# A change to a kernel

A Trainium2 kernel in raw Bass. Each change is traced through the code before it is run; then its result is given, and at the end why.

## The inputs

From the reference program:

~~~python
D_MODEL = 1024
BATCH = 1
SEQ = 1024
DEPTH = 2
D_MIX = D_MODEL
HEAD_DIM = 64
D_M = D_MIX // 4
M_HEADS = D_M // HEAD_DIM
M_CHUNK = 64
D_A = D_MIX // 4
A_HEADS = D_A // HEAD_DIM
IDX_HEADS = 4
IDX_DIM = 64
TOPK_MAX = 256
Q_BLOCK = 128
D_S = D_MIX // 2
S_HEADS = D_S // HEAD_DIM
S_GROUPS = 2
S_STATE = 128
S_CONV = 4
S_CHUNK = 64
CONV_DIM = D_S + 2 * S_GROUPS * S_STATE
ROPE_THETA = 500000.0
ROPE_DIM = HEAD_DIM // 4
D_FF = -(-8 * D_MODEL // (3 * 256)) * 256
EPS = 1e-6
N_IN = (4 * D_M + 2 * M_HEADS) + (3 * D_A + IDX_HEADS * IDX_DIM + IDX_DIM + IDX_HEADS) + (D_S + CONV_DIM + S_HEADS)
kernel_name = "hymba_style_mlstm_dsa_ssd_hybrid"
_drawn_inputs = setup_inputs
def setup_inputs(seed: int = 0) -> dict:
    key = jax.random.key(seed)
    ks = jax.random.split(key, 18)
    f32 = jnp.float32
    nrm = lambda k, shape, s: jax.random.normal(k, shape, f32) * s
    x = jax.random.normal(ks[0], (BATCH, SEQ, D_MODEL), f32)
    positions = jnp.broadcast_to(jnp.arange(SEQ, dtype=jnp.int32), (BATCH, SEQ))
    norm_w = 1.0 + nrm(ks[1], (DEPTH, 4, D_MODEL), 0.02)
    w_in = nrm(ks[2], (DEPTH, D_MODEL, N_IN), D_MODEL ** -0.5)
    i_bias = nrm(ks[3], (DEPTH, M_HEADS), 0.1)
    f_bias = jax.random.uniform(ks[4], (DEPTH, M_HEADS), f32, 3.0, 6.0)
    mlstm_gate_bias = jnp.concatenate([i_bias, f_bias], axis=-1)
    mlstm_norm_w = 1.0 + nrm(ks[5], (DEPTH, D_M), 0.02)
    conv_w = nrm(ks[6], (DEPTH, S_CONV, CONV_DIM), S_CONV ** -0.5)
    conv_b = nrm(ks[7], (DEPTH, CONV_DIM), 0.02)
    dt0 = jnp.exp(jax.random.uniform(ks[8], (DEPTH, S_HEADS), f32, math.log(1e-3), math.log(1e-1)))
    dt_bias = dt0 + jnp.log(-jnp.expm1(-dt0))
    a_log = jnp.log(jax.random.uniform(ks[9], (DEPTH, S_HEADS), f32, 1.0, 16.0))
    d_skip = 1.0 + nrm(ks[10], (DEPTH, S_HEADS), 0.1)
    ssd_norm_w = 1.0 + nrm(ks[11], (DEPTH, D_S), 0.02)
    w_out = nrm(ks[12], (DEPTH, D_MIX, D_MODEL), D_MIX ** -0.5)
    w_gate = nrm(ks[13], (DEPTH, D_MODEL, D_FF), D_MODEL ** -0.5)
    w_up = nrm(ks[14], (DEPTH, D_MODEL, D_FF), D_MODEL ** -0.5)
    w_down = nrm(ks[15], (DEPTH, D_FF, D_MODEL), D_FF ** -0.5)
    return {"x": x, "positions": positions, "norm_w": norm_w, "w_in": w_in,
            "mlstm_gate_bias": mlstm_gate_bias, "mlstm_norm_w": mlstm_norm_w,
            "conv_w": conv_w, "conv_b": conv_b, "dt_bias": dt_bias, "a_log": a_log,
            "d_skip": d_skip, "ssd_norm_w": ssd_norm_w, "w_out": w_out,
            "w_gate": w_gate, "w_up": w_up, "w_down": w_down}
def setup_inputs(seed=0):
    import zlib
    import numpy as np
    out = dict(_drawn_inputs(seed))
    spreads = {}
    factors = {}
    for name, (base, spread) in spreads.items():
        noise = np.random.default_rng([zlib.crc32(name.encode()), seed]).standard_normal(out[name].shape)
        drawn = base * np.exp(spread * noise) if base else spread * noise
        out[name] = __import__('jax').numpy.asarray(drawn.astype(out[name].dtype))
    for name, factor in factors.items():
        out[name] = (out[name] * factor).astype(out[name].dtype)
    return out
~~~

## The kernel

This version passes the check below. Parts that the changes do not touch are left out, as marked.

~~~python
from contextlib import ExitStack
import numpy as np
import concourse.bass as bass
from concourse import mybir
F32 = mybir.dt.float32
F32R = mybir.dt.float32r
I32 = mybir.dt.int32
ACT = mybir.ActivationFunctionType
ALU = mybir.AluOpType
AX = mybir.AxisListType
P = 128
D = 1024
S = 1024
# ... lines 14 to 19 stand in the diff
AH = 4
SH = 8
SG = 2
DFF = 2816
FB = DFF // 256
TOPK = 256
EPS = 1e-6
# ... lines 27 to 37 left out
U_XBC, U_SZ, U_MQ, U_MK, U_MV, U_MO = 10, 18, 22, 24, 26, 28
# ... lines 39 to 45 left out
W_X, W_B, W_C, W_Z, W_MQ, W_MK, W_MV, W_MO = 0, 4, 6, 8, 12, 14, 16, 18
NW = 20
N_WOUT = KT
N_UNITS = N_PROJ + N_WOUT + 6 * FB
K_ID, K_TRI, K_NEG, K_ROT, K_SEL, K_PAIR, K_RST, K_FRQ = 0, 128, 256, 384, 512, 1536, 1792, 2816
N_CONST = 2817
class Signal:
    def __init__(self, sem, per_layer):
        self.sem, self.per_layer = sem, per_layer
# ... lines 55 to 78 left out
def build(nc, x, positions, norm_w, w_in, gate_b, m_norm_w, conv_w, conv_b, dt_bias, a_log, d_skip, s_norm_w,
          w_out, w_gate, w_up, w_down, table, out):
    rot = nc.dram_tensor("rot_scratch", [2, P, S], F32).ap()
    spill = nc.dram_tensor("proj_scratch", [NW, P, S], F32).ap()
    xmid = nc.dram_tensor("xmid_scratch", [S, D], F32).ap()
    ctx = ExitStack()
    with ctx:
        def sb(name, shape, dt=F32, stack=ctx):
            return stack.enter_context(nc.sbuf_tensor(name, shape, dt))
        def sig(name, per_layer):
            return Signal(ctx.enter_context(nc.semaphore(name)), per_layer)
        ps = ctx.enter_context(nc.psum_tensor("ps", [P, 8, HALF], F32))
        act_hi = sb("act_hi", [P, KT, S], F32R)
        act_lo = sb("act_lo", [P, KT, S], F32R)
# ... lines 93 to 95 left out
        cst = sb("cst", [P, N_CONST])
        ident = cst[:, K_ID:K_ID + P]
        nrow = [sb(f"nrow{s}", [P, D]) for s in range(2)]
        small = sb("small", [P, 64])
        dskip = sb("dskip", [P, SH])
        mnw = sb("mnw", [P, MH * HD])
        snw = sb("snw", [P, SH * HD])
        mix_mem = ExitStack()
        def mb(name, shape, dt=F32):
# ... lines 105 to 116 stand in the diff
        decm = mb("decm", [P, 2, NT])
        decs = mb("decs", [P, SH, NT])
        convc = mb("convc", [P, KT, 8])
# ... lines 120 to 125 stand in the diff
        iq = ab("iq", [P, 2, S])
        smr = ab("smr", [P, S])
        cosf = ab("cosf", [P, S])
        sinf = ab("sinf", [P, S])
        tap = [ab(f"tap{k}", [P, S]) for k in range(4)]
        max8 = ab("max8", [P, 8])
        bcol = ab("bcol", [P, 4])
        cwr = ab("cwr", [8, KT * P])
        a_mem.close()
# ... lines 135 to 143 stand in the diff
        xw = bb("xw", [P, SH, HD])
        wk = bb("wk", [P, MH, HD])
        y = bb("y", [P, SH, HD])
        nd = bb("nd", [P, MH, HD + 1])
        catr = bb("catr", [P, 768])
        catf = bb("catf", [P, 2, P])
        cmem = bb("cmem", [P, 2, 2, HD + 1])
        smem = bb("smem", [P, SH, HD])
# ... lines 152 to 212 left out
        def passed(sp):
            sp.sem_inc(sp_go, 1)
# ... lines 215 to 225 left out
        def tiles(ap):
            return ap.rearrange("p (k n) -> p k n", n=P)
# ... lines 228 to 266 left out
        L = ctx.enter_context(nc.Fori(0, DEPTH))
# ... lines 268 to 273 left out
        heads = lambda a, n: a.rearrange("p (h n) -> p h n", n=n)
        lg, pt, oatt = [iq[:, 0], iq[:, 1]], [ik, smr], [cosf[:, 0:AH * HD], cosf[:, AH * HD:2 * AH * HD]]
        mx, nb, sm_, rs = 32, 36, 40, 48
# ... lines 277 to 289 left out
        with nc.Block() as block:
# ... lines 291 to 340 left out
                def lo(u):
                    pool.wait_ge(*w_hi(L, u + 1))
                    src = smw[:, :, :].rearrange("p k n -> p (k n)") if u == 0 else raw[u % 2][:, :]
                    pool.tensor_tensor(wlo[u % 2][:, :], src, whi[u % 2][:, :].bitcast(F32), ALU.subtract)\
                        .then_inc(w_lo.sem, 1)
# ... lines 346 to 371 left out
                def hi(u):
                    if u == 0:
                        act.wait_ge(*sm_in(L, 64))
                        src = smw[:, :, :].rearrange("p k n -> p (k n)")
                    else:
                        act.wait_ge(*raw_in[u % 2](L, raw_wait(u)))
                        src = raw[u % 2][:, :]
                    if u >= 2:
                        act.wait_ge(*pj(L, u - 1))
                    act.activation(whi[u % 2][:, :], src, ACT.Copy).then_inc(w_hi.sem, 1)
# ... lines 382 to 672 left out
            def _(v):
# ... lines 674 to 745 left out
                for c in range(NT):
                    sc = score[:, sbase[c]:sbase[c] + width[c]]
                    for h in range(AH):
# ... lines 749 to 753 left out
                        else:
                            v.wait_ge(*acc(L, m))
                            v.scalar_tensor_tensor(out=sc, in0=src, scalar=iwc[:, c, h:h + 1], in1=sc,
                                                   op0=ALU.mult, op1=ALU.add).then_inc(acc.sem, 1)
                for c in range(NT):
                    diag = score[:, sbase[c] + c * P:sbase[c] + width[c]]
                    v.wait_ge(*acc(L, (c + 1) * AH))
                    v.tensor_tensor(diag, diag, cst[:, K_NEG:K_NEG + P], ALU.add).then_inc(masked.sem, 1)
                v.wait_ge(*masked(L, NT))
                for c in range(2):
# ... lines 764 to 766 left out
                    v.tensor_copy(n[:, c * P:], cst[:, K_NEG:K_NEG + P]).then_inc(c_clear.sem, 1)
                v.wait_ge(*c_clear(L, 4))
                def maximum(m):
# ... lines 770 to 776 left out
                    v.tensor_tensor_reduce(lg[m % 2][:, 0:width[c]], unit_psum(m)[:, 0:width[c]],
                                           score[:, sbase[c]:sbase[c] + width[c]], 1.0, -3.4e38, ALU.add, ALU.max,
                                           small[:, mx + m % 2:mx + m % 2 + 1]).then_inc(c_max.sem, 1)
# ... lines 780 to 782 left out
                def rows_out(c):
                    v.wait_ge(*c_pv(L, AH * (c + 1)))
                    if c >= 2:
                        v.wait_ge(*c_cat(L, c - 1))
                    v.reciprocal(small[:, rs:rs + AH], small[:, sm_ + AH * (c % 2):sm_ + AH * (c % 2) + AH]).then_inc(c_out.sem, 1)
# ... lines 788 to 791 left out
                def lo_rows(c):
                    v.wait_ge(*c_hi(L, c + 1))
                    v.tensor_tensor(act_lo[:, 2:4, c * P:(c + 1) * P], ps[:, 6 + c % 2, 256:512].rearrange("p (k n) -> p k n", n=P),
                                    act_hi[:, 2:4, c * P:(c + 1) * P].bitcast(F32), ALU.subtract).then_inc(c_lo.sem, 1)
# ... lines 796 to 805 left out
                v.memset(small[:, 60:61], 0.0)
                for c in range(2, NT):
                    sc = score[:, sbase[c]:sbase[c] + width[c]]
# ... lines 809 to 811 left out
                    for i in range(parts):
                        with v.Fori(rounds * i // parts, rounds * (i + 1) // parts) as r:
# ... lines 814 to 816 left out
                            v.drain()
                        if i < len(pairs):
                            attend(pairs[i])
                    v.tensor_scalar(sc, sc, TAKEN, NEG, ALU.not_equal, ALU.mult).then_inc(selected.sem, 1)
                for m in range(ATT_B, N_PAIRS):
# ... lines 822 to 829 stand in the diff
        weighted = sig("weighted", 4 * NT)
        m_arg_ps = sig("m_arg_ps", NT)
        m_qk = sig("m_qk", NT)
        s_arg_ps = sig("s_arg_ps", NT)
        s_bc = sig("s_bc", NT)
        m_inter = sig("m_inter", NT)
        s_inter = sig("s_inter", NT)
        m_arg = sig("m_arg", NT)
        s_arg = sig("s_arg", NT)
        m_exp = sig("m_exp", NT)
        s_exp = sig("s_exp", NT)
        m_tri = sig("m_tri", NT)
        s_tri = sig("s_tri", NT)
        m_p = sig("m_p", NT)
        s_p = sig("s_p", NT)
        m_num = sig("m_num", NT)
        s_y = sig("s_y", NT)
        m_upd = sig("m_upd", NT)
# ... lines 848 to 854 stand in the diff
        cat_hi = sig("cat_hi", 2 * NT)
        cat_lo = sig("cat_lo", NT)
        bank = lambda i: ps[:, i, :]
        M_SS, M_RS, S_SS, S_RS = 32, 36, 40, 44
        DEN = 48
        with nc.Block() as block:
# ... lines 861 to 1084 stand in the diff
        x_out = [sig(f"x_out{s}", 16 * NT // 2) for s in range(2)]
        d_mm = sig("d_mm", NT)
        d_s1 = sig("d_s1", 3 * NT)
        d_mix = sig("d_mix", NT)
        d_x = sig("d_x", NT)
        d_s2 = sig("d_s2", 3 * NT)
# ... lines 1091 to 1097 left out
        def stats(act, done, at_count, src, junk, s):
            act.activation(junk, src, ACT.Square, accum_out=small[:, s:s + 1]).then_inc(done.sem, 1)
            act.wait_ge(*done(L, at_count + 1))
            act.activation(small[:, s + 1:s + 2], small[:, s:s + 1], ACT.Ln, bias=EPS, scale=1.0 / D).then_inc(done.sem, 1)
            act.wait_ge(*done(L, at_count + 2))
            act.activation(small[:, s + 2:s + 3], small[:, s + 1:s + 2], ACT.Exp, scale=-0.5).then_inc(done.sem, 1)
        with nc.Block() as block:
            @block.sync
            def _(sp):
# ... lines 1107 to 1118 left out
                sp.dma_start(nrow[0][:, :], row(L, norm_w)[:, 1].broadcast_to([P, D])).then_inc(d_par.sem, 16)
                sp.dma_start(nrow[1][:, :], row(L, norm_w)[:, 2].broadcast_to([P, D])).then_inc(d_par.sem, 16)
# ... lines 1121 to 1133 left out
            def _(pool):
                for k in range(KT):
                    u = U_WO + k
                    pool.wait_ge(*w_hi(L, u + 1))
                    pool.tensor_tensor(wolo[:, k], raw[u % 2][:, :], wohi[:, k].bitcast(F32), ALU.subtract).then_inc(w_lo.sem, 1)
            @block.tensor
            def _(pe):
                def mix(t):
# ... lines 1142 to 1145 left out
                    rows = slice(t * P, (t + 1) * P)
# ... lines 1147 to 1166 left out
            def _(act):
# ... lines 1168 to 1172 left out
                def hi(t):
                    act.wait_ge(*d_turn(L, t + 1))
                    act.activation(act_hi[:, :, t * P:(t + 1) * P], tiles(turn_bank(t)), ACT.Copy).then_inc(d_hi.sem, 1)
# ... lines 1176 to 1188 left out
                def lo(t):
                    v.wait_ge(*d_hi(L, t + 1))
                    v.tensor_tensor(act_lo[:, :, t * P:(t + 1) * P], tiles(turn_bank(t)),
                                    act_hi[:, :, t * P:(t + 1) * P].bitcast(F32), ALU.subtract).then_inc(d_lo.sem, 1)
# ... lines 1193 to 1293 left out
                def gate(b, j):
                    act.wait_ge(*pj(L, N_PROJ + 4 * b + 2 * j + 1))
                    if not (isinstance(b, int) and b == 0 and j == 0):
                        act.wait_ge(*hidden(L, 2 * b + j))
                    act.activation(sg[:, :], unit_psum(0), ACT.Silu).then_inc(silu.sem, 1)
# ... lines 1299 to 1414 left out
~~~

## The check

Each version is built for the chip and then run in the instruction-level simulator with its race detector on. The run must end, and the outputs must be finite and agree with the reference within bounds. A version can fail by a data race, a semaphore race, a deadlock, NaN or inf, wrong values, a read of memory that it has not written, or a refusal by the build. The simulator fills memory that was never written with NaN and refuses most reads of bytes that still belong to an earlier tile.

## Change 1, to the kernel above

~~~diff
--- before.py
+++ after.py
@@ -14,6 +14,8 @@
 DEPTH = 2
 KT = D // P
 NT = S // P
+PLACES = 3
+assert (NT - 2) % PLACES == 0
 HALF = 512
 HD = 64
 MH = 4
@@ -105,12 +107,8 @@
             return sb(name, shape, dt, mix_mem)
         width = [(c + 1) * P for c in range(NT)]
         sbase = [sum(width[:c]) for c in range(NT)]
-        score = mb("score", [P, sum(width)])
-        ak = mb("ak", [P, 2, S])
-        aq = mb("aq", [P, 2, S])
         mrow = mb("mrow", [P, S])
         arow = mb("arow", [P, S])
-        avr = mb("avr", [P, NT, AH * HD])
         gcol = mb("gcol", [P, NT, 4, MH])
         scol = mb("scol", [P, NT, 4, SH])
         iwc = mb("iwc", [P, NT, AH])
@@ -120,6 +118,10 @@
         a_mem = ExitStack()
         def ab(name, shape, dt=F32):
             return sb(name, shape, dt, a_mem)
+        score = ab("score", [P, sum(width)])
+        ak = ab("ak", [P, 2, S])
+        aq = ab("aq", [P, 2, S])
+        avr = ab("avr", [P, NT, AH * HD])
         smw = ab("smw", [P, KT, P])
         stage = [ab(f"stage{s}", [P, 3 + S]) for s in range(2)]
         ik = ab("ik", [P, S])
@@ -135,9 +137,9 @@
         b_mem = ExitStack()
         def bb(name, shape, dt=F32):
             return sb(name, shape, dt, b_mem)
-        wc = [bb(f"wc{s}", [P, NW, P]) for s in range(2)]
-        rw = bb("rw", [P, 12, P])
-        vaug = bb("vaug", [P, MH, HD + 1])
+        wc = [bb(f"wc{s}", [P, NW, P]) for s in range(PLACES)]
+        rw = [bb(f"rw{s}", [P, 12, P]) for s in range(PLACES)]
+        vaug = [bb(f"vaug{s}", [P, MH, HD + 1]) for s in range(PLACES)]
         pm = bb("pm", [P, MH, P])
         pss = bb("pss", [P, SH, P])
         xdt = bb("xdt", [P, SH, HD])
@@ -822,8 +824,8 @@
                     attend(m)
                 rows_out(NT - 1)
                 lo_rows(NT - 1)
-        chunk_in = [sig(f"chunk_in{s}", 16 * NT // 2) for s in range(2)]
-        b_clear = sig("b_clear", 3)
+        chunk_in = [sig(f"chunk_in{s}", 16 * len(range(s, NT, PLACES))) for s in range(PLACES)]
+        b_clear = sig("b_clear", PLACES + 2)
         chunk_done = sig("chunk_done", NT + 1)
         turned = sig("turned", 4 * NT)
         rowed = sig("rowed", 4 * NT)
@@ -848,7 +850,8 @@
         s_upd = sig("s_upd", NT)
         m_state = sig("m_state", 4 * NT)
         s_state = sig("s_state", 2 * NT)
-        m_v = sig("m_v", 11 * NT)
+        m_v = sig("m_v", 10 * NT)
+        gated = sig("gated", NT)
         s_v = sig("s_v", 8 * NT)
         b_stat = sig("b_stat", 4 * NT)
         cat_ps = sig("cat_ps", 2 * NT)
@@ -861,224 +864,297 @@
             @block.sync
             def _(sp):
                 by_token = spill.rearrange("j p t -> p j t")
-                for s in range(2):
-                    sp.dma_start(wc[s][:, :, :], by_token[:, :, s * P:(s + 1) * P]).then_inc(chunk_in[s].sem, 16)
-                with sp.Fori(1, NT // 2) as i:
-                    for s in range(2):
-                        c = 2 * i + s
-                        sp.wait_ge(*chunk_done(L, c))
-                        passed(sp)
-                        sp.dma_start(wc[s][:, :, :], by_token[:, :, bass.ds(c * P, P)]).then_inc(chunk_in[s].sem, 16)
+                for c in range(NT):
+                    if c >= PLACES:
+                        sp.wait_ge(*chunk_done(L, c - PLACES + 2))
+                    sp.dma_start(wc[c % PLACES][:, :, :], by_token[:, :, c * P:(c + 1) * P]).then_inc(chunk_in[c % PLACES].sem, 16)
+            def pipeline(engine, step, last):
+                step(0, 0, 0)
+                with engine.Fori(0, (NT - 2) // PLACES) as i:
+                    for k in range(PLACES):
+                        step(PLACES * i + k + 1, (k + 1) % PLACES, i + (k + 1) // PLACES)
+                step(NT - 1, (NT - 1) % PLACES, (NT - 1) // PLACES)
+                last()
             @block.gpsimd
             def _(pool):
-                pool.memset(vaug[:, :, HD:HD + 1], 1.0).then_inc(b_clear.sem, 1)
+                for s in range(PLACES):
+                    pool.memset(vaug[s][:, :, HD:HD + 1], 1.0).then_inc(b_clear.sem, 1)
                 pool.memset(cmem[:, :, :, :], 0.0).then_inc(b_clear.sem, 1)
                 pool.memset(smem[:, :, :], 0.0).then_inc(b_clear.sem, 1)
                 tri = cst[:, K_TRI:K_TRI + P].rearrange("p (o n) -> p o n", o=1)
-                with pool.Fori(0, NT) as c:
-                    of = lambda t, q, n, w: t[:, bass.ds(c, 1), q, :].rearrange("p o (h e) -> p (o h) e", e=1)\
-                        .broadcast_to([P, n, w])
+                def step(c, s, n):
+                    first = isinstance(c, int) and c == 0
+                    if isinstance(c, int):
+                        of = lambda t, q, n, w: t[:, c:c + 1, q, :].rearrange("p o (h e) -> p (o h) e", e=1)\
+                            .broadcast_to([P, n, w])
+                    else:
+                        of = lambda t, q, n, w: t[:, bass.ds(c, 1), q, :].rearrange("p o (h e) -> p (o h) e", e=1)\
+                            .broadcast_to([P, n, w])
                     pool.wait_ge(*rowed(L, 4 * c + 2))
-                    mk = rw[:, 6:8, :].rearrange("p a b -> p (a b)")
+                    if not first:
+                        pool.wait_ge(*m_upd(L, c))
+                    mk = rw[s][:, 6:8, :].rearrange("p a b -> p (a b)")
                     pool.tensor_tensor(wk[:, :, :], heads(mk, HD), of(gcol, 2, MH, HD), ALU.mult).then_inc(weighted.sem, 1)
-                    xr = heads(rw[:, 0:4, :].rearrange("p a b -> p (a b)"), HD)
+                    xr = heads(rw[s][:, 0:4, :].rearrange("p a b -> p (a b)"), HD)
+                    if not first:
+                        pool.wait_ge(*s_y(L, c))
                     pool.tensor_tensor(xdt[:, :, :], xr, of(scol, 3, SH, HD), ALU.mult).then_inc(weighted.sem, 1)
                     pool.wait_ge(*m_exp(L, c + 1))
                     pool.tensor_tensor(pm[:, :, :], pm[:, :, :], tri.broadcast_to([P, MH, P]), ALU.mult).then_inc(m_tri.sem, 1)
                     pool.wait_ge(*s_exp(L, c + 1))
                     pool.tensor_tensor(pss[:, :, :], pss[:, :, :], tri.broadcast_to([P, SH, P]), ALU.mult).then_inc(s_tri.sem, 1)
+                    if not first:
+                        pool.wait_ge(*s_upd(L, c))
                     pool.tensor_tensor(xw[:, :, :], xr, of(scol, 2, SH, HD), ALU.mult).then_inc(weighted.sem, 1)
                     pool.wait_ge(*weighted(L, 4 * c + 3))
                     pool.tensor_tensor(xr, xr, dskip[:, :].rearrange("p (h e) -> p h e", e=1).broadcast_to([P, SH, HD]),
                                        ALU.mult).then_inc(weighted.sem, 1)
+                pipeline(pool, step, lambda: None)
             @block.tensor
             def _(pe):
-                with pe.Fori(0, NT // 2) as i2:
-                    for s in range(2):
-                        c = 2 * i2 + s
-                        w = wc[s]
-                        now = bass.ds(c * P, P)
-                        pe.wait_ge(*chunk_in[s](L, 16 * (i2 + 1)))
-                        pe.wait_ge(*b_clear(L, 3))
-                        pe.wait_ge(*chunk_done(L, c + 1))
-                        for b, js in enumerate(((0, 1, 2, 3), (4, 5, W_MK, W_MK + 1), (8, 9, 10, 11), (W_MV, W_MV + 1))):
-                            for i, j in enumerate(js):
-                                mm = pe.transpose(bank(b)[:, i * P:(i + 1) * P], w[:, j], ident)
-                            mm.then_inc(turned.sem, 1)
-                        for h in range(MH):
-                            mm = pe.matmul(bank(5)[:, h * P:(h + 1) * P], cst[0:MH, K_SEL + P * h:K_SEL + P * (h + 1)],
-                                           mrow[0:MH, now], start=True, stop=True)
-                        mm.then_inc(m_arg_ps.sem, 1)
-                        for h in range(MH):
-                            q = slice(HD * (h % 2), HD * (h % 2) + HD)
-                            mm = pe.matmul(bank(4 + 3 * (h % 2))[:, (h // 2) * P:(h // 2 + 1) * P], w[q, W_MK + h // 2], w[q, W_MQ + h // 2],
-                                           start=True, stop=True)
-                        mm.then_inc(m_qk.sem, 1)
-                        for g in range(SG):
-                            mm = pe.matmul(bank(6)[:, g * P:(g + 1) * P], w[:, W_B + g], w[:, W_C + g], start=True, stop=True)
-                        mm.then_inc(s_bc.sem, 1)
-                        pe.wait_ge(*rowed(L, 4 * c + 2))
-                        for h in range(SH):
-                            mm = pe.matmul(bank(h // 4)[:, (h % 4) * P:(h % 4 + 1) * P],
-                                           cst[0:SH, K_SEL + P * h:K_SEL + P * (h + 1)], arow[0:SH, now], start=True, stop=True)
-                        mm.then_inc(s_arg_ps.sem, 1)
-                        pe.wait_ge(*rowed(L, 4 * c + 4))
-                        for p in range(2):
-                            mm = pe.matmul(bank(2)[:, 130 * p:130 * (p + 1)], w[:, W_MQ + p],
-                                           cmem[:, p].rearrange("p a b -> p (a b)"), start=True, stop=True)
-                        mm.then_inc(m_inter.sem, 1)
-                        for g in range(SG):
-                            mm = pe.matmul(bank(3)[:, 256 * g:256 * (g + 1)], w[:, W_C + g],
-                                           smem[:, 4 * g:4 * g + 4].rearrange("p a b -> p (a b)"), start=True, stop=True)
-                        mm.then_inc(s_inter.sem, 1)
-                        pe.wait_ge(*weighted(L, 4 * c + 1))
-                        pe.wait_ge(*m_arg(L, c + 1))
-                        for p in range(2):
-                            mm = pe.matmul(bank(5)[:, 130 * p:130 * (p + 1)], wk[:, 2 * p:2 * p + 2].rearrange("p a b -> p (a b)"),
-                                           vaug[:, 2 * p:2 * p + 2].rearrange("p a b -> p (a b)"), start=True, stop=True)
-                        mm.then_inc(m_upd.sem, 1)
-                        pe.wait_ge(*m_p(L, c + 1))
-                        for h in range(MH):
-                            mm = pe.matmul(bank(4)[:, 65 * h:65 * (h + 1)], pm[:, h], vaug[:, h], start=True, stop=True)
-                        mm.then_inc(m_num.sem, 1)
-                        pe.wait_ge(*weighted(L, 4 * c + 3))
-                        for g in range(SG):
-                            mm = pe.matmul(bank(7)[:, 256 * g:256 * (g + 1)], rw[:, 4 + g],
-                                           xw[:, 4 * g:4 * g + 4].rearrange("p a b -> p (a b)"), start=True, stop=True)
-                        mm.then_inc(s_upd.sem, 1)
-                        pe.wait_ge(*s_p(L, c + 1))
-                        for h in range(SH):
-                            mm = pe.matmul(bank(6)[:, HD * h:HD * (h + 1)], pss[:, h], xdt[:, h], start=True, stop=True)
-                        mm.then_inc(s_y.sem, 1)
-                        pe.wait_ge(*m_v(L, 11 * c + 10))
-                        for i in range(2):
-                            mm = pe.transpose(bank(1)[:, i * P:(i + 1) * P], catr[:, i * P:(i + 1) * P], ident)
-                        mm.then_inc(cat_ps.sem, 1)
-                        pe.wait_ge(*s_v(L, 8 * c + 8))
-                        for i in range(4):
-                            mm = pe.transpose(bank(0)[:, i * P:(i + 1) * P], catr[:, (2 + i) * P:(3 + i) * P], ident)
-                        mm.then_inc(cat_ps.sem, 1)
+                pe.wait_ge(*b_clear(L, PLACES + 2))
+                def turns(c, s, n):
+                    w = wc[s]
+                    pe.wait_ge(*chunk_in[s](L, 16 * n + 16))
+                    if not (isinstance(c, int) and c == 0):
+                        pe.wait_ge(*s_arg(L, c))
+                        pe.wait_ge(*m_v(L, 10 * c - 9))
+                        pe.wait_ge(*s_v(L, 8 * c - 7))
+                    for b, js in enumerate(((0, 1, 2, 3), (4, 5, W_MK, W_MK + 1), (8, 9, 10, 11), (W_MV, W_MV + 1))):
+                        for i, j in enumerate(js):
+                            mm = pe.transpose(bank(b)[:, i * P:(i + 1) * P], w[:, j], ident)
+                        mm.then_inc(turned.sem, 1)
+                def begin(c, s):
+                    w = wc[s]
+                    first = isinstance(c, int) and c == 0
+                    now = slice(c * P, (c + 1) * P) if isinstance(c, int) else bass.ds(c * P, P)
+                    if not first:
+                        pe.wait_ge(*m_v(L, 10 * c - 8))
+                    for h in range(MH):
+                        mm = pe.matmul(bank(5)[:, h * P:(h + 1) * P], cst[0:MH, K_SEL + P * h:K_SEL + P * (h + 1)],
+                                       mrow[0:MH, now], start=True, stop=True)
+                    mm.then_inc(m_arg_ps.sem, 1)
+                    pe.wait_ge(*rowed(L, 4 * c + 2))
+                    for h in range(SH):
+                        mm = pe.matmul(bank(h // 4)[:, (h % 4) * P:(h % 4 + 1) * P],
+                                       cst[0:SH, K_SEL + P * h:K_SEL + P * (h + 1)], arow[0:SH, now], start=True, stop=True)
+                    mm.then_inc(s_arg_ps.sem, 1)
+                    if not first:
+                        pe.wait_ge(*s_state(L, 2 * c))
+                        if not (isinstance(c, int) and c == 1):
+                            pe.wait_ge(*chunk_done(L, c))
+                    for h in range(MH):
+                        q = slice(HD * (h % 2), HD * (h % 2) + HD)
+                        mm = pe.matmul(bank(4 + 3 * (h % 2))[:, (h // 2) * P:(h // 2 + 1) * P], w[q, W_MK + h // 2], w[q, W_MQ + h // 2],
+                                       start=True, stop=True)
+                    mm.then_inc(m_qk.sem, 1)
+                    if not first:
+                        pe.wait_ge(*s_v(L, 8 * c - 6))
+                    for g in range(SG):
+                        mm = pe.matmul(bank(6)[:, g * P:(g + 1) * P], w[:, W_B + g], w[:, W_C + g], start=True, stop=True)
+                    mm.then_inc(s_bc.sem, 1)
+                def turn_m(c):
+                    pe.wait_ge(*m_v(L, 10 * c + 10))
+                    for i in range(2):
+                        mm = pe.transpose(bank(6)[:, (2 + i) * P:(3 + i) * P], catr[:, i * P:(i + 1) * P], ident)
+                    mm.then_inc(cat_ps.sem, 1)
+                def turn_s(c):
+                    pe.wait_ge(*s_v(L, 8 * c + 8))
+                    for i in range(4):
+                        mm = pe.transpose(bank(4)[:, i * P:(i + 1) * P], catr[:, (2 + i) * P:(3 + i) * P], ident)
+                    mm.then_inc(cat_ps.sem, 1)
+                def step(c, s, n):
+                    w = wc[s]
+                    first, last = (isinstance(c, int) and c == e for e in (0, NT - 1))
+                    pe.wait_ge(*rowed(L, 4 * c + 4))
+                    if not first:
+                        pe.wait_ge(*m_state(L, 4 * c))
+                    for p in range(2):
+                        mm = pe.matmul(bank(2)[:, 130 * p:130 * (p + 1)], w[:, W_MQ + p],
+                                       cmem[:, p].rearrange("p a b -> p (a b)"), start=True, stop=True)
+                    mm.then_inc(m_inter.sem, 1)
+                    if not first:
+                        pe.wait_ge(*s_state(L, 2 * c))
+                    for g in range(SG):
+                        mm = pe.matmul(bank(3)[:, 256 * g:256 * (g + 1)], w[:, W_C + g],
+                                       smem[:, 4 * g:4 * g + 4].rearrange("p a b -> p (a b)"), start=True, stop=True)
+                    mm.then_inc(s_inter.sem, 1)
+                    pe.wait_ge(*weighted(L, 4 * c + 1))
+                    pe.wait_ge(*m_arg(L, c + 1))
+                    for p in range(2):
+                        mm = pe.matmul(bank(5)[:, 130 * p:130 * (p + 1)], wk[:, 2 * p:2 * p + 2].rearrange("p a b -> p (a b)"),
+                                       vaug[s][:, 2 * p:2 * p + 2].rearrange("p a b -> p (a b)"), start=True, stop=True)
+                    mm.then_inc(m_upd.sem, 1)
+                    if not first:
+                        turn_m(c - 1)
+                    if not last:
+                        turns(c + 1, (s + 1) % PLACES, n + (s + 1) // PLACES)
+                    pe.wait_ge(*m_p(L, c + 1))
+                    if not first:
+                        turn_s(c - 1)
+                    pe.wait_ge(*m_state(L, 4 * c + 4))
+                    for h in range(MH):
+                        mm = pe.matmul(bank(5)[:, 65 * h:65 * (h + 1)], pm[:, h], vaug[s][:, h], start=True, stop=True)
+                    mm.then_inc(m_num.sem, 1)
+                    pe.wait_ge(*weighted(L, 4 * c + 3))
+                    for g in range(SG):
+                        mm = pe.matmul(bank(7)[:, 256 * g:256 * (g + 1)], rw[s][:, 4 + g],
+                                       xw[:, 4 * g:4 * g + 4].rearrange("p a b -> p (a b)"), start=True, stop=True)
+                    mm.then_inc(s_upd.sem, 1)
+                    pe.wait_ge(*s_p(L, c + 1))
+                    for h in range(SH):
+                        mm = pe.matmul(bank(6)[:, HD * h:HD * (h + 1)], pss[:, h], xdt[:, h], start=True, stop=True)
+                    mm.then_inc(s_y.sem, 1)
+                    if not last:
+                        begin(c + 1, (s + 1) % PLACES)
+                turns(0, 0, 0)
+                begin(0, 0)
+                def finish():
+                    turn_m(NT - 1)
+                    turn_s(NT - 1)
+                pipeline(pe, step, finish)
             @block.scalar
             def _(act):
                 act.preload_act_table_set("natural_log_exp_and_others")
-                act.wait_ge(*b_clear(L, 3))
-                with act.Fori(0, NT) as c:
+                def rows(c, s):
                     for b, (dst, src) in enumerate((
-                            (rw[:, 0:4], bank(0).rearrange("p (a b) -> p a b", b=P)),
-                            (rw[:, 4:8], bank(1).rearrange("p (a b) -> p a b", b=P)),
-                            (rw[:, 8:12], bank(2).rearrange("p (a b) -> p a b", b=P)),
-                            (vaug[:, :, 0:HD], heads(bank(3)[:, 0:256], HD)))):
+                            (rw[s][:, 0:4], bank(0).rearrange("p (a b) -> p a b", b=P)),
+                            (rw[s][:, 4:8], bank(1).rearrange("p (a b) -> p a b", b=P)),
+                            (rw[s][:, 8:12], bank(2).rearrange("p (a b) -> p a b", b=P)),
+                            (vaug[s][:, :, 0:HD], heads(bank(3)[:, 0:256], HD)))):
                         act.wait_ge(*turned(L, 4 * c + b + 1))
                         act.activation(dst, src, ACT.Copy).then_inc(rowed.sem, 1)
+                def rsqrt(c, n, ss, rs, w, size):
+                    act.activation(small[:, rs:rs + w], small[:, ss:ss + w], ACT.Ln, bias=EPS, scale=1.0 / size)\
+                       .then_inc(b_stat.sem, 1)
+                    act.wait_ge(*b_stat(L, 4 * c + n + 1))
+                    act.activation(small[:, rs:rs + w], small[:, rs:rs + w], ACT.Exp, scale=-0.5).then_inc(b_stat.sem, 1)
+                def hi(c):
+                    now = slice(c * P, (c + 1) * P) if isinstance(c, int) else bass.ds(c * P, P)
+                    act.wait_ge(*gated(L, c + 1))
+                    act.activation(act_hi[:, 0:2, now], catf[:, :, :], ACT.Copy).then_inc(cat_hi.sem, 1)
+                    act.wait_ge(*cat_ps(L, 2 * c + 2))
+                    act.activation(act_hi[:, 4:8, now], tiles(bank(4)), ACT.Copy).then_inc(cat_hi.sem, 1)
+                def step(c, s, n):
                     act.wait_ge(*m_arg(L, c + 1))
                     act.activation(pm[:, :, :], pm[:, :, :], ACT.Exp, scale=-1.0).then_inc(m_exp.sem, 1)
                     act.wait_ge(*s_arg(L, c + 1))
                     act.activation(pss[:, :, :], pss[:, :, :], ACT.Exp).then_inc(s_exp.sem, 1)
-                    def rsqrt(n, ss, rs, w, size):
-                        act.activation(small[:, rs:rs + w], small[:, ss:ss + w], ACT.Ln, bias=EPS, scale=1.0 / size)\
-                           .then_inc(b_stat.sem, 1)
-                        act.wait_ge(*b_stat(L, 4 * c + n + 1))
-                        act.activation(small[:, rs:rs + w], small[:, rs:rs + w], ACT.Exp, scale=-0.5).then_inc(b_stat.sem, 1)
-                    act.wait_ge(*m_v(L, 11 * c + 8))
-                    rsqrt(0, M_SS, M_RS, MH, HD)
+                    if not (isinstance(c, int) and c == 0):
+                        hi(c - 1)
+                    if not (isinstance(c, int) and c == NT - 1):
+                        rows(c + 1, (s + 1) % PLACES)
+                    act.wait_ge(*m_v(L, 10 * c + 8))
+                    rsqrt(c, 0, M_SS, M_RS, MH, HD)
                     act.wait_ge(*s_v(L, 8 * c + 6))
-                    rsqrt(2, S_SS, S_RS, SG, 256)
-                    act.wait_ge(*m_v(L, 11 * c + 11))
-                    now = bass.ds(c * P, P)
-                    act.activation(act_hi[:, 0:2, now], catf[:, :, :], ACT.Copy).then_inc(cat_hi.sem, 1)
-                    act.wait_ge(*cat_ps(L, 2 * c + 2))
-                    act.activation(act_hi[:, 4:8, now], tiles(bank(0)), ACT.Copy).then_inc(cat_hi.sem, 1)
+                    rsqrt(c, 2, S_SS, S_RS, SG, 256)
+                rows(0, 0)
+                pipeline(act, step, lambda: hi(NT - 1))
             @block.vector
             def _(v):
+                col = lambda k, n, w: small[:, k:k + n].rearrange("p (h e) -> p h e", e=1).broadcast_to([P, n, w])
+                yf = y[:, :, :].rearrange("p a b -> p (a b)")
+                def m_then(c, n, ins):
+                    ins.then_inc(m_v.sem, 1)
+                    v.wait_ge(*m_v(L, 10 * c + n))
+                def s_then(c, n, ins):
+                    ins.then_inc(s_v.sem, 1)
+                    v.wait_ge(*s_v(L, 8 * c + n))
+                def scale_out(c):
+                    v.wait_ge(*b_stat(L, 4 * c + 2))
+                    m_then(c, 9, v.tensor_tensor(heads(catr[:, 0:256], HD), heads(catr[:, 0:256], HD), col(M_RS, MH, HD), ALU.mult))
+                    m_then(c, 10, v.tensor_tensor(catr[:, 0:256], catr[:, 0:256], mnw[:, :], ALU.mult))
+                    v.wait_ge(*b_stat(L, 4 * c + 4))
+                    s_then(c, 7, v.tensor_tensor(heads(yf, 256), heads(yf, 256), col(S_RS, SG, 256), ALU.mult))
+                    s_then(c, 8, v.tensor_tensor(catr[:, 256:768], yf, snw[:, :], ALU.mult))
+                def gate(c, s):
+                    v.wait_ge(*cat_ps(L, 2 * c + 1))
+                    v.tensor_tensor(catf[:, :, :], tiles(bank(6)[:, 256:512]), wc[s][:, W_MO:W_MO + 2], ALU.mult)\
+                     .then_inc(gated.sem, 1)
+                def lo(c):
+                    now = slice(c * P, (c + 1) * P) if isinstance(c, int) else bass.ds(c * P, P)
+                    v.wait_ge(*cat_hi(L, 2 * c + 1))
+                    v.tensor_tensor(act_lo[:, 0:2, now], catf[:, :, :], act_hi[:, 0:2, now].bitcast(F32), ALU.subtract)\
+                     .then_inc(cat_lo.sem, 1)
+                    v.wait_ge(*cat_hi(L, 2 * c + 2))
+                    v.tensor_tensor(act_lo[:, 4:8, now], tiles(bank(4)), act_hi[:, 4:8, now].bitcast(F32), ALU.subtract)\
+                     .then_inc(chunk_done.sem, 1)
+                def step(c, s, n):
+                    at = slice(c, c + 1) if isinstance(c, int) else bass.ds(c, 1)
+                    first = isinstance(c, int) and c == 0
+                    one = lambda t, q, h: t[:, at, q, h:h + 1].rearrange("p o e -> p (o e)")
+                    of = lambda t, q, n, w: t[:, at, q, :].rearrange("p o (h e) -> p (o h) e", e=1).broadcast_to([P, n, w])
+                    v.wait_ge(*m_arg_ps(L, c + 1))
+                    for h in range(MH):
+                        ins = v.tensor_scalar(pm[:, h], bank(5)[:, h * P:(h + 1) * P], one(gcol, 0, h), 0.0,
+                                              ALU.subtract, ALU.max)
+                    ins.then_inc(m_arg.sem, 1)
+                    v.wait_ge(*s_arg_ps(L, c + 1))
+                    for h in range(SH):
+                        ins = v.tensor_scalar(pss[:, h], bank(h // 4)[:, (h % 4) * P:(h % 4 + 1) * P], one(scol, 0, h),
+                                              0.0, ALU.subtract, ALU.min)
+                    ins.then_inc(s_arg.sem, 1)
+                    if not first:
+                        scale_out(c - 1)
+                    v.wait_ge(*m_inter(L, c + 1))
+                    m_then(c, 1, v.tensor_tensor(nd[:, :, :], heads(bank(2)[:, 0:260], 65), of(gcol, 1, MH, 65), ALU.mult))
+                    v.wait_ge(*s_inter(L, c + 1))
+                    s_then(c, 1, v.tensor_tensor(y[:, :, :], heads(bank(3), HD), of(scol, 1, SH, HD), ALU.mult))
+                    v.wait_ge(*m_tri(L, c + 1))
+                    v.wait_ge(*m_qk(L, c + 1))
+                    for e in range(2):
+                        ins = v.tensor_tensor(pm[:, e::2], pm[:, e::2], heads(bank(4 + 3 * e)[:, 0:256], P), ALU.mult)
+                    ins.then_inc(m_p.sem, 1)
+                    if not first:
+                        gate(c - 1, (s - 1) % PLACES)
+                    v.wait_ge(*m_upd(L, c + 1))
+                    for p in range(2):
+                        for e in range(2):
+                            q = slice(HD * e, HD * e + HD)
+                            v.scalar_tensor_tensor(
+                                out=cmem[q, p, e], in0=cmem[q, p, e],
+                                scalar=decm[q, p, at],
+                                in1=bank(5)[q, 130 * p + 65 * e:130 * p + 65 * (e + 1)],
+                                op0=ALU.mult, op1=ALU.add).then_inc(m_state.sem, 1)
+                    v.wait_ge(*s_tri(L, c + 1))
+                    v.wait_ge(*s_bc(L, c + 1))
+                    for g in range(SG):
+                        gt = bank(6)[:, g * P:(g + 1) * P].rearrange("p (o n) -> p o n", o=1).broadcast_to([P, 4, P])
+                        ins = v.tensor_tensor(pss[:, 4 * g:4 * g + 4], pss[:, 4 * g:4 * g + 4], gt, ALU.mult)
+                    ins.then_inc(s_p.sem, 1)
+                    if not first:
+                        lo(c - 1)
+                    v.wait_ge(*m_num(L, c + 1))
+                    m_then(c, 2, v.tensor_tensor(nd[:, :, :], nd[:, :, :], heads(bank(5)[:, 0:260], 65), ALU.add))
+                    den = small[:, DEN:DEN + MH].rearrange("p (h e) -> p h e", e=1)
+                    m_then(c, 3, v.scalar_tensor_tensor(out=den, in0=nd[:, :, HD:HD + 1], scalar=-1.0,
+                                                        in1=nd[:, :, HD:HD + 1], op0=ALU.mult, op1=ALU.max))
+                    m_then(c, 4, v.tensor_tensor(den, den, of(gcol, 3, MH, 1), ALU.max))
+                    m_then(c, 5, v.reciprocal(small[:, DEN:DEN + MH], small[:, DEN:DEN + MH]))
+                    m_then(c, 6, v.tensor_tensor(heads(catr[:, 0:256], HD), nd[:, :, 0:HD], col(DEN, MH, HD), ALU.mult))
+                    hsq = nd[:, :, 0:HD]
+                    m_then(c, 7, v.tensor_tensor(hsq, heads(catr[:, 0:256], HD), heads(catr[:, 0:256], HD), ALU.mult))
+                    m_then(c, 8, v.tensor_reduce(small[:, M_SS:M_SS + MH], hsq, AX.X, ALU.add))
+                    v.wait_ge(*s_upd(L, c + 1))
+                    v.tensor_tensor(smem[:, :, :], smem[:, :, :],
+                                    decs[:, :, at].broadcast_to([P, SH, HD]), ALU.mult).then_inc(s_state.sem, 1)
+                    v.wait_ge(*s_state(L, 2 * c + 1))
+                    v.tensor_tensor(smem[:, :, :], smem[:, :, :], heads(bank(7), HD), ALU.add).then_inc(s_state.sem, 1)
+                    v.wait_ge(*s_y(L, c + 1))
+                    s_then(c, 2, v.tensor_tensor(y[:, :, :], y[:, :, :], heads(bank(6), HD), ALU.add))
+                    v.wait_ge(*weighted(L, 4 * c + 4))
+                    s_then(c, 3, v.tensor_tensor(y[:, :, :], y[:, :, :], heads(rw[s][:, 0:4].rearrange("p a b -> p (a b)"), HD), ALU.add))
+                    s_then(c, 4, v.tensor_tensor(y[:, :, :], y[:, :, :], heads(rw[s][:, 8:12].rearrange("p a b -> p (a b)"), HD), ALU.mult))
+                    for g in range(SG):
+                        yg = y[:, 4 * g:4 * g + 4].rearrange("p a b -> p (a b)")
+                        v.tensor_tensor_reduce(catr[:, 256 * (1 + g):256 * (2 + g)], yg, yg, 1.0, 0.0,
+                                               ALU.mult, ALU.add, small[:, S_SS + g:S_SS + g + 1]).then_inc(s_v.sem, 1)
+                def finish():
+                    scale_out(NT - 1)
+                    gate(NT - 1, (NT - 1) % PLACES)
+                    lo(NT - 1)
                 v.memset(small[:, 60:61], 0.0).then_inc(chunk_done.sem, 1)
-                with v.Fori(0, NT // 2) as i2:
-                    for s in range(2):
-                        c = 2 * i2 + s
-                        one = lambda t, q, h: t[:, bass.ds(c, 1), q, h:h + 1].rearrange("p o e -> p (o e)")
-                        of = lambda t, q, n, w: t[:, bass.ds(c, 1), q, :].rearrange("p o (h e) -> p (o h) e", e=1)\
-                            .broadcast_to([P, n, w])
-                        col = lambda k, n, w: small[:, k:k + n].rearrange("p (h e) -> p h e", e=1).broadcast_to([P, n, w])
-                        def m_then(n, ins):
-                            ins.then_inc(m_v.sem, 1)
-                            v.wait_ge(*m_v(L, 11 * c + n))
-                        def s_then(n, ins):
-                            ins.then_inc(s_v.sem, 1)
-                            v.wait_ge(*s_v(L, 8 * c + n))
-                        v.wait_ge(*m_arg_ps(L, c + 1))
-                        for h in range(MH):
-                            ins = v.tensor_scalar(pm[:, h], bank(5)[:, h * P:(h + 1) * P], one(gcol, 0, h), 0.0,
-                                                  ALU.subtract, ALU.max)
-                        ins.then_inc(m_arg.sem, 1)
-                        v.wait_ge(*s_arg_ps(L, c + 1))
-                        for h in range(SH):
-                            ins = v.tensor_scalar(pss[:, h], bank(h // 4)[:, (h % 4) * P:(h % 4 + 1) * P], one(scol, 0, h),
-                                                  0.0, ALU.subtract, ALU.min)
-                        ins.then_inc(s_arg.sem, 1)
-                        v.wait_ge(*m_inter(L, c + 1))
-                        m_then(1, v.tensor_tensor(nd[:, :, :], heads(bank(2)[:, 0:260], 65), of(gcol, 1, MH, 65), ALU.mult))
-                        v.wait_ge(*s_inter(L, c + 1))
-                        s_then(1, v.tensor_tensor(y[:, :, :], heads(bank(3), HD), of(scol, 1, SH, HD), ALU.mult))
-                        v.wait_ge(*m_tri(L, c + 1))
-                        v.wait_ge(*m_qk(L, c + 1))
-                        for e in range(2):
-                            ins = v.tensor_tensor(pm[:, e::2], pm[:, e::2], heads(bank(4 + 3 * e)[:, 0:256], P), ALU.mult)
-                        ins.then_inc(m_p.sem, 1)
-                        v.wait_ge(*m_upd(L, c + 1))
-                        for p in range(2):
-                            for e in range(2):
-                                q = slice(HD * e, HD * e + HD)
-                                v.scalar_tensor_tensor(
-                                    out=cmem[q, p, e], in0=cmem[q, p, e],
-                                    scalar=decm[q, p, bass.ds(c, 1)],
-                                    in1=bank(5)[q, 130 * p + 65 * e:130 * p + 65 * (e + 1)],
-                                    op0=ALU.mult, op1=ALU.add).then_inc(m_state.sem, 1)
-                        v.wait_ge(*s_tri(L, c + 1))
-                        v.wait_ge(*s_bc(L, c + 1))
-                        for g in range(SG):
-                            gt = bank(6)[:, g * P:(g + 1) * P].rearrange("p (o n) -> p o n", o=1).broadcast_to([P, 4, P])
-                            ins = v.tensor_tensor(pss[:, 4 * g:4 * g + 4], pss[:, 4 * g:4 * g + 4], gt, ALU.mult)
-                        ins.then_inc(s_p.sem, 1)
-                        v.wait_ge(*m_num(L, c + 1))
-                        m_then(2, v.tensor_tensor(nd[:, :, :], nd[:, :, :], heads(bank(4)[:, 0:260], 65), ALU.add))
-                        den = small[:, DEN:DEN + MH].rearrange("p (h e) -> p h e", e=1)
-                        m_then(3, v.scalar_tensor_tensor(out=den, in0=nd[:, :, HD:HD + 1], scalar=-1.0,
-                                                         in1=nd[:, :, HD:HD + 1], op0=ALU.mult, op1=ALU.max))
-                        m_then(4, v.tensor_tensor(den, den, of(gcol, 3, MH, 1), ALU.max))
-                        m_then(5, v.reciprocal(small[:, DEN:DEN + MH], small[:, DEN:DEN + MH]))
-                        m_then(6, v.tensor_tensor(heads(catr[:, 0:256], HD), nd[:, :, 0:HD], col(DEN, MH, HD), ALU.mult))
-                        hsq = nd[:, :, 0:HD]
-                        m_then(7, v.tensor_tensor(hsq, heads(catr[:, 0:256], HD), heads(catr[:, 0:256], HD), ALU.mult))
-                        m_then(8, v.tensor_reduce(small[:, M_SS:M_SS + MH], hsq, AX.X, ALU.add))
-                        v.wait_ge(*s_upd(L, c + 1))
-                        v.tensor_tensor(smem[:, :, :], smem[:, :, :],
-                                        decs[:, :, bass.ds(c, 1)].broadcast_to([P, SH, HD]), ALU.mult).then_inc(s_state.sem, 1)
-                        v.wait_ge(*s_state(L, 2 * c + 1))
-                        v.tensor_tensor(smem[:, :, :], smem[:, :, :], heads(bank(7), HD), ALU.add).then_inc(s_state.sem, 1)
-                        v.wait_ge(*s_y(L, c + 1))
-                        s_then(2, v.tensor_tensor(y[:, :, :], y[:, :, :], heads(bank(6), HD), ALU.add))
-                        v.wait_ge(*weighted(L, 4 * c + 4))
-                        s_then(3, v.tensor_tensor(y[:, :, :], y[:, :, :], heads(rw[:, 0:4].rearrange("p a b -> p (a b)"), HD), ALU.add))
-                        s_then(4, v.tensor_tensor(y[:, :, :], y[:, :, :], heads(rw[:, 8:12].rearrange("p a b -> p (a b)"), HD), ALU.mult))
-                        for g in range(SG):
-                            yg = y[:, 4 * g:4 * g + 4].rearrange("p a b -> p (a b)")
-                            s_then(5 + g, v.tensor_tensor_reduce(catr[:, 256 * (1 + g):256 * (2 + g)], yg, yg, 1.0, 0.0,
-                                                                 ALU.mult, ALU.add, small[:, S_SS + g:S_SS + g + 1]))
-                        v.wait_ge(*b_stat(L, 4 * c + 2))
-                        m_then(9, v.tensor_tensor(heads(catr[:, 0:256], HD), heads(catr[:, 0:256], HD), col(M_RS, MH, HD), ALU.mult))
-                        m_then(10, v.tensor_tensor(catr[:, 0:256], catr[:, 0:256], mnw[:, :], ALU.mult))
-                        v.wait_ge(*b_stat(L, 4 * c + 4))
-                        yf = y[:, :, :].rearrange("p a b -> p (a b)")
-                        s_then(7, v.tensor_tensor(heads(yf, 256), heads(yf, 256), col(S_RS, SG, 256), ALU.mult))
-                        s_then(8, v.tensor_tensor(catr[:, 256:768], yf, snw[:, :], ALU.mult))
-                        v.wait_ge(*cat_ps(L, 2 * c + 1))
-                        m_then(11, v.tensor_tensor(catf[:, :, :], tiles(bank(1)[:, 0:256]), wc[s][:, W_MO:W_MO + 2], ALU.mult))
-                        now = bass.ds(c * P, P)
-                        v.wait_ge(*cat_hi(L, 2 * c + 1))
-                        v.tensor_tensor(act_lo[:, 0:2, now], catf[:, :, :], act_hi[:, 0:2, now].bitcast(F32), ALU.subtract)\
-                         .then_inc(cat_lo.sem, 1)
-                        v.wait_ge(*cat_hi(L, 2 * c + 2))
-                        v.tensor_tensor(act_lo[:, 4:8, now], tiles(bank(0)), act_hi[:, 4:8, now].bitcast(F32), ALU.subtract)\
-                         .then_inc(chunk_done.sem, 1)
+                pipeline(v, step, finish)
         U_WO = N_PROJ
         d_par = sig("d_par", 16 * 2)
         xr_in = [sig(f"xr_in{s}", 16 * NT // 2) for s in range(2)]
~~~

### Trace

1. The diff in order.
 - `PLACES = 3`, with an assert that 6 % 3 is 0.
 - `score`, `ak`, `aq`, `avr` move from `mix_mem` to `a_mem`.
 - `wc`, `rw`, `vaug` become three places each.
 - `chunk_in` has three semaphores and `b_clear` counts 5. `m_v` counts 10 per chunk, and `gated` is new.
 - sync: an unrolled loop; `passed(sp)` goes.
 - `pipeline`: step 0, then a loop of 2 trips × 3 steps, then step 7.
 - gpsimd: waits on `m_upd`, `s_y`, `s_upd`.
 - tensor: split into `turns`, `begin`, `step`, `turn_m`, `turn_s`. `m_num` moves from bank 4 to bank 5, and the output transposes move to banks 6 and 4.
 - scalar and vector: the tail of chunk c-1 runs inside step c.

2. Space. The four moved tensors take 18432 + 8192 + 8192 + 8192 = 43008 bytes. The peak of mix plus a is unchanged. Stage B loses those 43008 bytes from mix and gains 10240 (`wc`), 12288 (`rw`) and 2080 (`vaug`), so it shrinks. The printed uses of `score` lie in the earlier block; the stage B code names none of the four. Whether an omitted line uses one later is not visible.

3. Trip indices. Loop i = 0 gives c = 1, 2, 3 with places 1, 2, 0 and n = 0, 0, 1. Loop i = 1 gives c = 4, 5, 6 with places 1, 2, 0 and n = 1, 1, 2. Last is c = 7, place 1, n = 2, so `chunk_in[1]` needs 48. Places 0 and 1 load three chunks (48) and place 2 loads two (32). These equal the `sig` totals.

4. Per-layer counts. `b_clear` 3 + 1 + 1 = 5. `m_v`: 1 to 8 in `step`, 9 and 10 in `scale_out`. `s_v`: 1 to 4 by `s_then`, 5 and 6 by the two reduces, 7 and 8 in `scale_out`. `scale_out(c-1)` precedes `m_then(c, 1)` and `s_then(c, 1)`, so both count monotonically. `cat_ps` 2, `cat_hi` 2, `gated` 1 and `rowed` 4 per chunk; `chunk_done` is 1 + 8. All match.

5. Reload of `wc`. Chunk c waits `chunk_done(L, c - PLACES + 2)`: chunk 3 waits for 2, the memset plus `lo(0)`. `lo(0)` waits `cat_hi(2)`, which follows `cat_ps(2)`, issued after every chunk 0 matmul on the tensor queue; the Trainium skill's tensor page says matmuls complete in program order. The vector read of `W_MO` in `gate(0)` is signalled by `gated`, then `hi`, then `lo`. Closed. Only one load per semaphore is in flight, so the skill's DMA warning about two transfers sharing one does not arise.

6. `passed(sp)` increments `sp_go`; its consumers, if any, are left out. The new DMA has a static address and takes its wait directly. No printed line waits on `sp_go`; this stays a small unknown.

7. Does the scalar engine's lost `b_clear` wait expose `vaug` or a state read? The tensor queue waits `b_clear(5)` before `turns(0)`; `rows` waits `turned`. Closed transitively. Vector touches `cmem` and `smem` only after `m_upd` and `s_upd`, behind the same wait.

8. Banks 0 to 3. `turns(c)` waits `s_arg(c)`, `m_v(10c-9)` and `s_v(8c-7)`. For c = 1 these are 1, 1, 1, the chunk 0 reads of banks 0/1, 2 and 3. `begin(c)` overwrites 0/1 after `rowed(4c+2)`; `m_inter` and `s_inter` write 2/3 after `rowed(4c+4)`. Closed.

9. Bank 5. `m_arg_ps(c)`, vector read `m_arg`, `m_upd` after `m_arg(c+1)`, four cmem reads, `m_num` after `m_state(4c+4)`, read by `m_then(c, 2)`; `begin(c+1)` waits `m_v(10c+2)`. Closed.

10. Bank 4. `m_qk` in cols 0:256, read before `m_p`; `turn_s(c-1)` follows `m_p(c+1)`. Scalar `hi` reads, then vector `lo` after `cat_hi(2c)`. `begin(c+1)` waits `chunk_done(c+1)`, which includes `lo(c-1)`. For c+1 = 1 the skipped wait covers nothing, since no `lo` exists yet and `m_p(1)` was waited. At the end there is no `begin(8)`: can `turn_s(7)` overwrite bank 4 under `lo(6)`? `turn_s(7)` waits `s_v(64)`, produced by vector after `lo(6)` in its FIFO, with waits on completion between. Closed.

11. Bank 6. `s_bc(c)` in 0:256 and `turn_m(c-1)` in 256:512 share a bank. A tensor write beside a vector read of either half would collide under the skill's PSUM page. Vector reads 0:256 in the `s_p` block only after `gate(c-1)`, which waits `cat_ps(2c-1)`, so the transposes have landed. The earlier `s_y(c-1)` read is signalled by `s_v(8c-6)` before `s_bc(c)`. A start clears bits and not data, so the scores survive. `s_y(c)` waits `s_p(c+1)`, later than `gate` on vector. Closed.

12. Bank 7. `m_qk`, read by `m_p`; `s_upd` after; its read is signalled by `s_state(2c+2)`, waited by `begin(c+1)`. Closed.

13. `rw` and `vaug`. `rows(c+1)` reuses the place of chunk c-2. It follows `hi(c-1)`, which waits `gated(c)` from vector step c. By then vector had waited `weighted`, `m_num`, `s_upd`, `s_y` and its own `s_then` reads for c-2. For c = 0 and 1 the places are fresh. Closed.

14. Pool buffers. `wk` waits `m_upd(c)`, `xdt` waits `s_y(c)`, `xw` waits `s_upd(c)`, each the previous chunk's reader. `pm` and `pss` are rewritten by vector after it waited `m_num` and `s_y` of the previous chunk.

15. `catr`, `catf`, `y`, `nd`, `small`. `catr[0:256]` is rewritten by `m_then(c, 6)` after `gate(c-1)` waited the transpose. The rest is junked by the reduces after `lo(c-1)` waited `cat_hi(2c)`. `catf` is rewritten by `gate(c-1)` after `lo(c-2)`. The unwaited last reduces are covered, because `scale_out` touches `y` only after `b_stat(4c+4)`, behind `s_v(8c+6)`. `M_RS` is rewritten after `m_v(10c+8)`, later than `scale_out(c-1)`. `nd` and `y` start again only after their waited last reads.

16. Deadlock, middle step c = 4. Tensor: `m_inter(4)`, `m_upd(4)`, then `turn_m(3)` needs `m_v(40)`: vector `scale_out(3)`, needing scalar `rsqrt(3)`, done in scalar step 3. `turns(5)` needs DMA 5, needing `chunk_done(4)` = `lo(2)`, in vector step 3. `m_p(5)` needs scalar `m_exp`, which precedes `hi(3)`. `hi(3)` needs `gated(4)` and `turn_s(3)`; vector reaches `gate(3)` after `m_p(5)`, and `turn_s(3)` needs only `m_p(5)` and `s_v(32)`. `lo(3)` then passes, `m_num`, `s_upd` and `s_y` proceed, and `begin(5)` needs `rows(5)`, fed by `turns(5)`. No cycle. Step 7 omits next-chunk work and `finish` drains chunk 7 in matching order on tensor, scalar and vector.

17. Operand shapes. Integer c uses `slice` and loop c uses `bass.ds`, both keeping the dimension, so `decm[q, p, at]` stays [64, 1]. No gpsimd operand lies in PSUM.

18. No fault follows from the printed lines. The riskiest new access is the shared bank 6, closed by `v.wait_ge(*cat_ps(L, 2 * c + 1))` in `gate`; the residue is `sp_go` and the omitted users of the moved tensors. The forecast is a pass.

Verdict before the run: it passes the check (chance of passing: 85 in 100).

### Result

The version passed the check.

## Why change 1 passed

A near version deadlocked:

~~~text
DeadlockException: Deadlock detected!
simulate(): machine quiescent with 5 timeline(s) still parked — deadlock:
  Core 0: PE waits for SP, SP waits for DVE, DVE waits for ACT, ACT waits for PE.
  The program has branches, so an instruction said to be still to come may never run.
  Core 0: PE is stuck at I-5017 (EventSemaphore, just before kernel.py:927): chunk_in0 (Sem151) is 16 and must be >= 32. SP I-4628 (DMACopy, kernel.py:866) adds 16 on each pass of its loop, and SP is stuck in that loop at I-4642; 1 more instruction would add to it.
[cut]
~~~

From that version to this one (the hunks that bear on the fault; 10 others are left out):

~~~diff
--- before.py
+++ after.py
@@ -15,4 +15,6 @@
 KT = D // P
 NT = S // P
+PLACES = 3
+assert (NT - 2) % PLACES == 0
 HALF = 512
 HD = 64
@@ -136,7 +138,7 @@
         def bb(name, shape, dt=F32):
             return sb(name, shape, dt, b_mem)
-        wc = [bb(f"wc{s}", [P, NW, P]) for s in range(2)]
-        rw = [bb(f"rw{s}", [P, 12, P]) for s in range(2)]
-        vaug = [bb(f"vaug{s}", [P, MH, HD + 1]) for s in range(2)]
+        wc = [bb(f"wc{s}", [P, NW, P]) for s in range(PLACES)]
+        rw = [bb(f"rw{s}", [P, 12, P]) for s in range(PLACES)]
+        vaug = [bb(f"vaug{s}", [P, MH, HD + 1]) for s in range(PLACES)]
         pm = bb("pm", [P, MH, P])
         pss = bb("pss", [P, SH, P])
@@ -863,27 +865,23 @@
             def _(sp):
                 by_token = spill.rearrange("j p t -> p j t")
-                for s in range(2):
-                    sp.dma_start(wc[s][:, :, :], by_token[:, :, s * P:(s + 1) * P]).then_inc(chunk_in[s].sem, 16)
-                with sp.Fori(1, NT // 2) as i:
-                    for s in range(2):
-                        c = 2 * i + s
-                        sp.wait_ge(*chunk_done(L, c))
-                        passed(sp)
-                        sp.dma_start(wc[s][:, :, :], by_token[:, :, bass.ds(c * P, P)]).then_inc(chunk_in[s].sem, 16)
+                for c in range(NT):
+                    if c >= PLACES:
+                        sp.wait_ge(*chunk_done(L, c - PLACES + 2))
+                    sp.dma_start(wc[c % PLACES][:, :, :], by_token[:, :, c * P:(c + 1) * P]).then_inc(chunk_in[c % PLACES].sem, 16)
             def pipeline(engine, step, last):
-                step(0, 0)
-                with engine.Fori(0, NT // 2 - 1) as i:
-                    for s in range(2):
-                        step(2 * i + s + 1, 1 - s)
-                step(NT - 1, (NT - 1) % 2)
+                step(0, 0, 0)
+                with engine.Fori(0, (NT - 2) // PLACES) as i:
+                    for k in range(PLACES):
+                        step(PLACES * i + k + 1, (k + 1) % PLACES, i + (k + 1) // PLACES)
+                step(NT - 1, (NT - 1) % PLACES, (NT - 1) // PLACES)
                 last()
             @block.gpsimd
             def _(pool):
-                for s in range(2):
+                for s in range(PLACES):
                     pool.memset(vaug[s][:, :, HD:HD + 1], 1.0).then_inc(b_clear.sem, 1)
                 pool.memset(cmem[:, :, :, :], 0.0).then_inc(b_clear.sem, 1)
                 pool.memset(smem[:, :, :], 0.0).then_inc(b_clear.sem, 1)
                 tri = cst[:, K_TRI:K_TRI + P].rearrange("p (o n) -> p o n", o=1)
-                def step(c, s):
+                def step(c, s, n):
                     first = isinstance(c, int) and c == 0
                     if isinstance(c, int):
@@ -915,8 +913,8 @@
             @block.tensor
             def _(pe):
-                pe.wait_ge(*b_clear(L, 4))
-                def turns(c, s):
+                pe.wait_ge(*b_clear(L, PLACES + 2))
+                def turns(c, s, n):
                     w = wc[s]
-                    pe.wait_ge(*chunk_in[s](L, 8 * (c - s) + 16))
+                    pe.wait_ge(*chunk_in[s](L, 16 * n + 16))
                     if not (isinstance(c, int) and c == 0):
                         pe.wait_ge(*s_arg(L, c))
@@ -991,5 +989,5 @@
                         turn_m(c - 1)
                     if not last:
-                        turns(c + 1, 1 - s)
+                        turns(c + 1, (s + 1) % PLACES, n + (s + 1) // PLACES)
                     pe.wait_ge(*m_p(L, c + 1))
                     if not first:
~~~

The riskiest place is the tensor queue in `step(c)`: `turns(c + 1, ...)` stands ahead of `turn_s(c - 1)`, so its wait on `chunk_in` holds back those transposes.

With two places, chunk 2 reuses `wc[0]`, and its load waits `chunk_done(L, c)` at 2, which is the memset plus `lo(0)`. `lo(0)` waits `cat_hi` 2, `hi(0)` waits `cat_ps` 2, and that comes from `turn_s(0)`, queued behind `turns(2)`. The message shows this ring: PE to SP to DVE to ACT to PE, with I-5017 seeing `chunk_in0` at 16 and needing 32. The printed part of it names neither `cat_hi` nor `cat_ps`; those links come from the code.

With `PLACES = 3`, chunk c+1 replaces chunk c-2. `sp.wait_ge(*chunk_done(L, c - PLACES + 2))` then asks for `lo(c-2)`, whose `turn_s(c-2)` was issued one tensor step earlier. Chunk 2 loads with no wait; chunk 3 needs `lo(0)`, after `turn_s(0)` in step 1, before `turns(3)` in step 2. The deciding rule is queue order, read from the code: a wait must not depend on an instruction later in its own queue. The simulator pass settles nothing about the chip.

The trace in hindsight. The forecast was right. Step 16 decided it: DMA 5 needs `chunk_done(4)`, hence `lo(2)` from vector step 3, before tensor step 4 reaches `turns(5)`; step 5 supplied the reload count. Step 16 is thin: it does not list the `s_arg(5)`, `m_v(41)` and `s_v(33)` waits of `turns(5)`, which vector meets before `m_p(5)`, and does not say that two places would close the ring. Steps 2 and 6 rested on left-out lines, any later users of the moved tensors and any `sp_go` consumers; the result settles both for this check.

To carry over. When a software pipeline prefetches chunk c+1 ahead of finishing chunk c-1 on one queue, trace the buffer-release wait back through every engine: the work on that queue that this wait depends on must be issued before that prefetch.
